# A change to a kernel

A Trainium2 kernel in Tile. Each change is traced through the code before it is run; then its result is given, and at the end why.

## The reference

~~~python
import numpy as np
def setup_inputs():
    m, k, n = 4096, 4096, 4096
    return {
        "a": np.random.randn(m, k).astype(np.float32),
        "b": np.random.randn(k, n).astype(np.float32),
        "bias": np.random.randn(n).astype(np.float32),
    }
def reference(a: np.ndarray, b: np.ndarray, bias: np.ndarray) -> np.ndarray:
    return np.tanh(np.matmul(a, b) + bias)
import numpy as _np_drawn
_drawn = setup_inputs
def setup_inputs():
    _np_drawn.random.seed(43460892)
    return _drawn()
~~~

## The kernel

This version passes the check below.

~~~python
from contextlib import ExitStack
import concourse.bass as bass
import concourse.tile as tile
from concourse import mybir
from concourse._compat import with_exitstack
from concourse.bass import ds
P = 128
QP = 32
NB = 512
NCW = 2 * NB
T = 16
TB = 4
TP = T // 2
G = 2
WARM = 8
fp32 = mybir.dt.float32
fp16 = mybir.dt.float16
ADD = mybir.AluOpType.add
SUB = mybir.AluOpType.subtract
MUL = mybir.AluOpType.mult
TANH = mybir.ActivationFunctionType.Tanh
COPY = mybir.ActivationFunctionType.Copy
PRODUCTS = {
    0: ("m2", "s2", "b11"),
    2: ("m5", "s5", "b22"),
    4: ("m3", "a11", "d3"),
    5: ("m1", "s1", "d1"),
    6: ("m4", "a22", "d4"),
    8: ("m6", "s6", "e6"),
    10: ("m7", "s7", "e7"),
}
SLOTS = 7
QUADS = ("a11", "a12", "a21", "a22")
AQ1 = [[f"{i}_{blk}" for i in ("d3", "d1", "d4", "e6")] for blk in (2, 3)]
SPILL = (
    [f"e7_{blk}" for blk in range(4)],
    [f"{i}_1" for i in ("d3", "d1", "d4", "e6")],
)
LAND = [f"{i}_0" for i in ("d3", "d1", "d4", "e6")]
@with_exitstack
def kernel_body(
    ctx: ExitStack,
    tc: tile.TileContext,
    a: bass.AP,
    b: bass.AP,
    bias: bass.AP,
    out: bass.AP,
):
    nc = tc.nc
    M, K = a.shape
    K2, N = b.shape
    assert (M, K, K2, N) == (4096, 4096, 4096, 4096)
    NC = N // NCW
    NP = M // (2 * P)
    KQ = K // 4
    singles = ctx.enter_context(tc.tile_pool(name="singles", bufs=1))
    bops = ctx.enter_context(tc.tile_pool(name="bops", bufs=1))
    quads = ctx.enter_context(tc.tile_pool(name="quads", bufs=2))
    sums = ctx.enter_context(tc.tile_pool(name="sums", bufs=3))
    wide = ctx.enter_context(tc.tile_pool(name="wide", bufs=8))
    temps = ctx.enter_context(tc.tile_pool(name="temps", bufs=2))
    outs = ctx.enter_context(tc.tile_pool(name="outs", bufs=3))
    psum = ctx.enter_context(tc.tile_pool(name="psum", bufs=1, space=bass.MemoryType.PSUM))
    dram = ctx.enter_context(tc.tile_pool(name="dram", bufs=1, space=bass.MemoryType.DRAM))
    ctx.enter_context(tc.manual_schedule())
    def tt(out_, in0, in1, op):
        nc.vector.tensor_tensor(out=out_, in0=in0, in1=in1, op=op)
    zeros = singles.tile([P, NB], fp16, name="zeros")
    ident = singles.tile([P, P], fp16, name="ident")
    scratch = [dram.tile([P, 4, T, P], fp16, name=f"scratch_{i}") for i in range(NP)]
    def bank(n, s, what):
        two = items[n][2] is not None
        if what == "z":
            return banks[4 + 2 * (n % 2) + (s if two else 0)]
        return banks[(0 if what == "d" else 2) + (s if two else n % 2)]
    items = []
    for c in range(NC):
        order = list(range(NP)) if c % 2 == 0 else list(range(NP - 1, -1, -1))
        duo = tuple(order[:2])
        if c > 0:
            items += [(c, duo, 0, True), (c, duo, 1, True)]
        items += [(c, (i,), None, False) for i in order[2 if c else 2 * G:-2]]
        duo = tuple(reversed(order[-2:]))
        if c < NC - 1:
            items += [(c, duo, 0, False), (c, duo, 1, False)]
        else:
            items += [(c, (i,), None, False) for i in order[-2:]]
    early = {*range(2 * G + 1, NP - 2, 2), NP - 2, NP - 1}
    def again(n):
        return items[n][3]
    def stays(n):
        return n + 2 < len(items) and items[n + 2][3]
    def natural(n):
        c, pairs, part, _ = items[n]
        return not again(n) and (c == 0 or (c == 1 and pairs[0] not in early))
    def kept(n):
        c, pairs, part, _ = items[n]
        return natural(n) and (c == 1 or pairs[0] in early)
    nat, aset = {}, {}
    def load_nat(n, r):
        c, pairs, part, _ = items[n]
        for u in range(2):
            if part is None:
                if n == 0:
                    tl = bops.tile([P, 2, KQ], fp16, name="nat", tag=SPILL[1][2 * r + u])
                else:
                    tl = wide.tile([P, 2, KQ], fp16, name="nat", tag="wide")
                for q in (0, 2, 1, 3):
                    src = a[ds((2 * pairs[0] + r) * P + u * 2 * QP, 2 * QP), ds(q * KQ, KQ)]
                    nc.gpsimd.dma_start(
                        out=tl[ds(q * QP, QP), :, :],
                        in_=src.rearrange("(mb p) k -> p mb k", p=QP),
                    )
            else:
                tl = wide.tile([P, 4, 2, TP * QP], fp16, name="nat", tag="wide")
                for q in (0, 2, 1, 3):
                    for h in range(2):
                        k0 = q * KQ + h * T * QP + part * TP * QP
                        src = a[ds((2 * pairs[u] + r) * P, P), ds(k0, TP * QP)]
                        nc.gpsimd.dma_start(
                            out=tl[ds(q * QP, QP), :, h, :],
                            in_=src.rearrange("(mb p) k -> p mb k", p=QP),
                        )
            nat[n, r, u] = tl
    def quad(n, name):
        if name not in aset[n]:
            aset[n][name] = quads.tile([P, T, P], fp16, name=name, tag=name)
        return aset[n][name]
    def transpose(dst, src, h, t0):
        nt = src.shape[-1] // QP
        split = [(0, nt, "P mb (t x) -> P mb t x")]
        if h == 0 and t0 == 0:
            split = [(0, TB, "P mb (x t) -> P mb t x"), (TB, nt - TB, split[0][2])]
        for t, n, order in split:
            nc.vector.transpose(
                dst[:, ds(t, n), :].rearrange("P t (mb p) -> P mb t p", p=QP),
                src[:, :, ds(t * QP, n * QP)].rearrange(order, x=QP),
            )
    def turn(n, name, u):
        c, pairs, part, _ = items[n]
        r, h = int(name[1]) - 1, int(name[2]) - 1
        t0 = 0
        if part is None:
            src = nat[n, r, u][:, :, ds(h * T * QP, T * QP)]
            dst = quad(n, name)[:, :, ds(u * 2 * QP, 2 * QP)]
        else:
            t0 = part * TP
            src = nat[n, r, u][:, :, h, :]
            dst = quad(n, name)[:, ds(u * TP, TP), :]
        transpose(dst, src, h, t0)
    def stored(n, name):
        c, pairs, part, _ = items[n]
        i = QUADS.index(name)
        if part is None:
            return [(quad(n, name), scratch[pairs[0]][:, i, :, :])]
        return [
            (quad(n, name)[:, ds(s * TP, TP), :], scratch[p][:, i, ds(part * TP, TP), :])
            for s, p in enumerate(pairs)
        ]
    def keep(n, name):
        if kept(n):
            for here, there in stored(n, name):
                nc.sync.dma_start(out=there, in_=here)
    def fetch(n, name):
        for here, there in stored(n, name):
            nc.sync.dma_start(out=here, in_=there)
    def asum(n, name):
        s = aset[n]
        x, y = {
            "s2": ("a21", "a22"), "s5": ("a12", "a11"), "s1": ("a22", "a11"),
            "s6": ("a21", "a11"), "s7": ("a22", "a12"),
        }[name]
        over = {"s6": "a21", "s7": "a12"}.get(name)
        if over is None or stays(n):
            s[name] = sums.tile([P, T, P], fp16, name=name, tag="sum")
        else:
            s[name] = s[over]
        tt(s[name], s[x], s[y], SUB)
    bop, raw = {}, {}
    def new_bop(name, blk):
        bop[name, blk] = bops.tile([P, TB, NB], fp16, name=f"{name}_{blk}", tag=f"{name}_{blk}")
        return bop[name, blk]
    def load_b(dst, c, blk, h, j):
        off = b.offset + (h * T + blk * TB) * QP * N + c * NCW + j * NB
        dx, dt = (1, QP) if h or blk else (TB, 1)
        for q in (0, 2, 1, 3):
            src = bass.AP(
                tensor=b.tensor, offset=off + q * KQ * N, ap=[[dx * N, QP], [dt * N, TB], [1, NB]]
            )
            nc.gpsimd.dma_start(out=dst[ds(q * QP, QP)], in_=src)
    def load_raw(name, c, blk):
        raw[name, blk] = wide.tile([P, TB, NB], fp16, name=name, tag="wide")
        load_b(raw[name, blk], c, blk, *((0, 1) if name == "b12" else (1, 0)))
    def load_op(name, c, blk):
        load_b(new_bop(name, blk), c, blk, *((0, 0) if name == "b11" else (1, 1)))
    def bsum(name, blk):
        x, y, op = {
            "d3": ("b12", "b22", ADD), "d1": ("b11", "b22", SUB), "d4": ("b11", "b21", ADD),
            "e6": ("b11", "b12", ADD), "e7": ("b21", "b22", ADD),
        }[name]
        x, y = (bop[i, blk] if (i, blk) in bop else raw[i, blk] for i in (x, y))
        tt(new_bop(name, blk), x, y, op)
    def load_bias(c, queue=nc.sync):
        src = bias[ds(c * NCW, NCW)]
        queue.dma_start(
            out=bias_bc, in_=bass.AP(tensor=src.tensor, offset=src.offset, ap=[[0, P], *src.ap])
        )
    state, asides = {}, {}
    def last_product(n, left, right):
        c, (pair,), part, _ = items[n]
        st = state[n, 0]
        halves = (
            (st["v"], ds(0, NB // 2), nc.sync), (st["w"], ds(NB // 2, NB // 2), nc.scalar)
        )
        for to, half, queue in halves:
            for t in range(T):
                nc.tensor.matmul(
                    to[:, half], aset[n][left][:, t, :], bop[right, t // TB][:, t % TB, half],
                    start=False, stop=t == T - 1, skip_group_check=True,
                )
            o = new_out()
            nc.scalar.activation(o[:, half], to[:, half], TANH)
            queue.dma_start(
                out=out[ds((2 * pair + 1) * P, P), ds(c * NCW + NB + half.start, NB // 2)],
                in_=o[:, half],
            )
    def product(n, what, left, right):
        c, pairs, part, _ = items[n]
        for s, pair in enumerate(pairs):
            st = state.setdefault((n, s), {})
            where = {"m2": "z", "m5": "z", "m1": "z", "m7": "z", "m3": "c", "m4": "d", "m6": "v"}[what]
            st[where] = bank(n, s, where)
            ts_ = range(T) if part is None else range(TP)
            for i, t in enumerate(ts_):
                at = aset[n][left][:, t + s * TP, :]
                tb = t if part is None else part * TP + t
                bt = bop[right, tb // TB][:, tb % TB, :]
                nc.tensor.matmul(
                    st[where], at, bt,
                    start=what == "m2" and i == 0, stop=i == len(ts_) - 1,
                    skip_group_check=True,
                )
            after(n, s, what, st)
    def store(o, pair, r, c, j):
        nc.sync.dma_start(
            out=out[ds((2 * pair + r) * P, P), ds(c * NCW + j * NB, NB)], in_=o
        )
    def new_out():
        return outs.tile([P, NB], fp32, name="o", tag="o")
    def result(src, *where):
        o = new_out()
        nc.scalar.activation(o, src, TANH)
        store(o, *where)
    def after(n, s, what, st):
        c, pairs, part, _ = items[n]
        pair = pairs[s]
        first, last = part in (None, 0), part in (None, 1)
        if what == "m2":
            add21 = bias_bc[:, :NB] if first else asides[pair][0]
            add12 = bias_bc[:, NB:] if first else asides[pair][1]
            st["d"] = bank(n, s, "d")
            tt(st["d"], st["z"], add21, ADD)
            st["s"] = temps.tile([P, NB], fp32, name="s", tag="sc")
            tt(st["s"], st["z"], add12, SUB)
        elif what == "m5":
            st["c"] = bank(n, s, "c")
            tt(st["c"], st["z"], st["s"], SUB)
        elif what == "m3":
            if last:
                st["cs"] = temps.tile([P, NB], fp32, name="cs", tag="sc")
                nc.scalar.copy(st["cs"], st["c"])
                if not first:
                    tt(st["cs"], st["cs"], asides[pair][2], ADD)
                result(st["c"], pair, 0, c, 1)
            else:
                asides[pair] = [
                    tl[:, i]
                    for tl in (wide.tile([P, 2, NB], fp32, name="aside", tag="wide") for _ in range(2))
                    for i in range(2)
                ]
                nc.scalar.copy(asides[pair][1], st["c"])
        elif what == "m1":
            if last:
                st["v"] = bank(n, s, "v")
                if n < len(items) - 1:
                    tt(st["v"], st["cs"], st["z"], SUB)
                else:
                    st["w"] = bank(n - 1, s, "z")
                    for to, half in ((st["v"], ds(0, NB // 2)), (st["w"], ds(NB // 2, NB // 2))):
                        tt(to[:, half], st["cs"][:, half], st["z"][:, half], SUB)
            else:
                st["v"] = bank(n, s, "v")
                nc.scalar.activation(st["v"], st["z"], COPY, scale=-1.0)
        elif what == "m4":
            if last:
                st["ds"] = temps.tile([P, NB], fp32, name="ds", tag="ds")
                nc.scalar.copy(st["ds"], st["d"])
                if not first:
                    tt(st["ds"], st["ds"], asides[pair][3], ADD)
                result(st["d"], pair, 1, c, 0)
            else:
                nc.scalar.copy(asides[pair][0], st["d"])
        elif what == "m6":
            if last:
                result(st["v"], pair, 1, c, 1)
            else:
                nc.scalar.copy(asides[pair][2], st["v"])
        else:
            if last:
                o = new_out()
                tt(o, st["ds"], st["z"], SUB)
                nc.scalar.activation(o, o, TANH)
                store(o, pair, 0, c, 0)
            else:
                nc.scalar.activation(asides[pair][3], st["z"], COPY, scale=-1.0)
    work = {}
    def at_slot(slot, f, *args):
        work.setdefault(slot, []).append((f, args))
    def prepare(n):
        s0 = SLOTS * (n - 1)
        if again(n):
            at_slot(s0, lambda: aset[n].update((i, aset[n - 2][i]) for i in QUADS))
        elif natural(n):
            at_slot(s0 - 7, load_nat, n, 1)
            at_slot(s0 - 4, load_nat, n, 0)
            turns = (("a22", (0, 0)), ("a21", (2, 2)), ("a11", (3, 4)), ("a12", (5, 5)))
            if n == 1:
                turns = (("a22", (1, 1)), *turns[1:])
            for name, at in turns if n else ():
                for u in range(2):
                    at_slot(s0 + at[u], turn, n, name, u)
                at_slot(s0 + at[1], keep, n, name)
            for names, slot in ((("a21", "a22"), -4), (("a11", "a12"), -2)) if n == 0 else ():
                for u in range(2):
                    for name in names:
                        at_slot(slot, turn, n, name, u)
                    if u == 0 and slot == -4:
                        at_slot(slot, bsum, "e7", 3)
        else:
            for name, at in (("a22", 0), ("a21", 1), ("a11", 2), ("a12", 4)):
                at_slot(s0 + at, fetch, n, name)
        late = stays(n)
        at_slot(s0 + 4, asum, n, "s2")
        at_slot(s0 + 6, asum, n, "s5")
        at_slot(s0 + 9, asum, n, "s1")
        end_ = n == len(items) - 1
        at_slot(s0 + (12 if late else 13 if end_ else 8 if n else 11), asum, n, "s6")
        at_slot(s0 + (15 if late else 12 if end_ else 13), asum, n, "s7")
    def change(c, part, n):
        s0 = SLOTS * n
        blks = (2 * part, 2 * part + 1)
        for i, blk in enumerate(blks):
            at_slot(s0 + 1, load_op, "b11", c, blk)
            at_slot(s0 + 3, load_op, "b22", c, blk)
            at_slot(s0 + (4 if part else -3), load_raw, "b12", c, blk)
            at_slot(s0 + (8 if part else -2), load_raw, "b21", c, blk)
            s1 = s0 + 2 * part + i
            at_slot(s1 + 8, bsum, "d3", blk)
            at_slot(s1 + 9, bsum, "e6", blk)
            at_slot(s1 + 11, bsum, "d1", blk)
            at_slot(s1 + 12, bsum, "d4", blk)
            at_slot(s1 + 13, bsum, "e7", blk)
    mb = {}
    def opening_b(names, blk):
        for name in names:
            if name in ("b11", "b22"):
                load_op(name, 0, blk)
            else:
                load_raw(name, 0, blk)
    def right(kt, j):
        h, t = divmod(kt, T)
        name = f"b{h + 1}{j + 1}"
        return (bop if h == j else raw)[name, t // TB][:, t % TB, :]
    def mm(m, j, kt, start=False, stop=False):
        h, t = divmod(kt, T)
        nc.tensor.matmul(
            mb[m % 4, j], aq[m, h][:, t, :], right(kt, j),
            start=start, stop=stop, skip_group_check=True,
        )
    def across(ms, j, k0, k1):
        for kt in range(k0, k1):
            for m in ms:
                mm(m, j, kt)
    def down(m, j, k0, k1, fresh=False, stop=False):
        for kt in range(k0, k1):
            mm(m, j, kt, fresh and kt == k0, stop and kt == k1 - 1)
    rows4 = [(m, j) for m in range(4) for j in range(2)]
    byhalf = [(m, j) for j in range(2) for m in range(4)]
    bytwos = [(m + r, j) for m in (0, 2) for j in range(2) for r in range(2)]
    swapped = [(m, j) for m in (1, 0, 3, 2) for j in range(2)]
    H1 = (2, 3, 0, 1)
    PLACE = (0, 1, 3, 2)
    g0, g1 = range(4), range(4, 8)
    aq = {}
    for m in g0:
        for h in range(2):
            name = f"a{m % 2 + 1}{h + 1}"
            aq[m, h] = quads.tile([P, T, P], fp16, name=f"o{name}", tag=name)
    for m in g1:
        for h in range(2):
            aq[m, h] = bops.tile([P, T, P], fp16, name="ao", tag=AQ1[h][m - 4])
    spill = {}
    def new_spill(g):
        for i, tag in enumerate(SPILL[g]):
            tl = bops.tile([P, 2, NB], fp32, name="spill", tag=tag)
            for j in range(2):
                spill[4 * g + i, j] = tl[:, j]
    def put_aside(m, j):
        nc.scalar.copy(spill[m, j], mb[m % 4, j])
    def add_bias(m, j, to):
        tt(to, spill[m, j], bias_bc[:, ds(j * NB, NB)], ADD)
    landed = {}
    def land(key, m, k0, nk, tag, nrow=1):
        h, t0 = divmod(k0, T)
        pool = {"sum": sums, "bias": singles}.get(tag, bops)
        tl = pool.tile([P, 4 * nrow, nk * QP], fp16, name="land", tag=tag)
        for q in (0, 2, 1, 3):
            src = a[ds(m * P, nrow * P), ds(q * KQ + h * T * QP + t0 * QP, nk * QP)]
            nc.gpsimd.dma_start(
                out=tl[ds(q * QP, QP)], in_=src.rearrange("(mb p) k -> p mb k", p=QP)
            )
        landed[key] = (tl, m, k0, nk)
    def turn_in(key, r=0):
        tl, m, k0, nk = landed[key]
        h, t0 = divmod(k0, T)
        transpose(aq[m + r, h][:, ds(t0, nk), :], tl[:, ds(4 * r, 4), :], h, t0)
    nc.vector.memset(zeros, 0.0)
    nc.vector.memset(ident, 1.0)
    def fill(n, w):
        ps = psum.tile([P, NB], fp32, name="warm", tag="ps_0")
        for i in range(n):
            nc.tensor.matmul(
                ps[:, ds(0, w)], zeros[:, :P], zeros[:, :w], start=i == 0, stop=i == n - 1
            )
    fill(WARM, NB)
    first = sums.tile([P, 4, 4, TB * QP], fp16, name="first", tag="sum")
    coarse = bops.tile([P, 4, TB * QP], fp32, name="coarse", tag=SPILL[1][0])
    for m in g0:
        src = a[ds(m * P, P), :].rearrange("p (q k) -> p q k", q=4)[:, :, ds(0, TB * QP)]
        if m == 0:
            nc.sync.dma_start(out=coarse, in_=src)
        else:
            nc.gpsimd.dma_start(out=first[:, m], in_=src)
        if m == 1:
            nc.gpsimd.affine_select(
                out=ident, in_=ident, compare_op=mybir.AluOpType.is_equal, fill=0.0,
                base=0, pattern=[[-1, P]], channel_multiplier=1,
            )
    opening_b(("b11", "b12"), 0)
    land(("g1a", 0), 4, 0, TP, "sum", 2)
    land(("g1a", 1), 6, 0, TP, "sum", 2)
    opening_b(("b11", "b12"), 1)
    land("g0b", 0, TB, TB, "bias", 4)
    land(("g0x", 0), 0, TP, TP, LAND[1], 2)
    land(("g0x", 1), 2, TP, TP, LAND[2], 2)
    opening_b(("b11", "b12"), 2)
    opening_b(("b11", "b12"), 3)
    def turn_first(m, copy):
        if m == 0:
            copy(first[:, m], coarse)
        tp = psum.tile([P, TB, P], fp16, name="tp", tag=f"ps_{4 + m}")
        for t in range(TB):
            nc.tensor.transpose(tp[:, t, :], first[:, m, :].rearrange("P q (x t) -> P t (q x)", t=TB)[:, t], ident)
        for t in range(0, TB, 2):
            copy(aq[m, 0][:, ds(t, 2), :], tp[:, ds(t, 2), :])
    def turn_pair(key):
        for r in range(2):
            turn_in(key, r)
    new_spill(0)
    turn_first(0, nc.vector.tensor_copy)
    fill(3, NB)
    turn_first(1, nc.scalar.copy)
    fill(3, NB)
    turn_first(2, nc.vector.tensor_copy)
    fill(2, NB)
    turn_first(3, nc.scalar.copy)
    fill(19, NB)
    turn_pair(("g1a", 0))
    turn_pair(("g1a", 1))
    for m, j in byhalf:
        i = 2 * PLACE[m] + j
        mb[m, j] = psum.tile([P, NB], fp32, name=f"ps_{i}", tag=f"ps_{i}")
        down(m, j, 0, TB, True, stop=True)
        put_aside(m, j)
    banks = [mb[PLACE[i // 2], i % 2] for i in range(8)]
    new_spill(1)
    for m, j in bytwos:
        down(4 + m, j, 0, TB, True)
    for m in g0:
        turn_in("g0b", m)
    bias_bc = singles.tile([P, NCW], fp32, name="bias_bc", tag="bias")
    load_bias(0, nc.gpsimd)
    land(("g1x", 0), 4, TP, TP, LAND[3], 2)
    land(("g1x", 1), 6, TP, TP, "sum", 2)
    land(("g1y", 0), 4, T + TP, TP, "sum", 2)
    land(("g1y", 1), 6, T + TP, TP, "sum", 2)
    for blk in H1[:2]:
        opening_b(("b21", "b22"), blk)
    land(("g1z", 0), 4, T, TP, LAND[0], 2)
    for m, j in byhalf:
        if m == 0:
            across(g1, j, TB, TP - 2)
        down(4 + m, j, TP - 2, TP, stop=True)
        put_aside(4 + m, j)
        nc.vector.tensor_copy(mb[m, j], spill[m, j])
    for m, j in byhalf:
        down(m, j, TB, TP)
    turn_pair(("g0x", 0))
    turn_pair(("g0x", 1))
    land(("g1z", 1), 6, T, TP, LAND[1], 2)
    for blk in H1[2:]:
        opening_b(("b21", "b22"), blk)
    for k0, k1 in ((TP, TP + TB), (TP + TB, T - 2)):
        for j in range(2):
            across(g0, j, k0, k1)
    turn_pair(("g1x", 0))
    for m, j in rows4:
        down(m, j, T - 2, T, stop=True)
        if m == 2 and j == 0:
            turn_pair(("g1x", 1))
        if j == 0:
            tl = quads.tile([P, 2, NB], fp32, name="spill", tag=f"a{m % 2 + 1}1")
            spill[m, 0], spill[m, 1] = tl[:, 0], tl[:, 1]
        put_aside(m, j)
        add_bias(4 + m, j, mb[m, j])
    rest = [outs, temps, outs, temps, outs, temps, temps]
    tags = ["o", "ds", "o", "ds", "o", "sc", "sc"]
    ended = [0]
    def end(m, j):
        i = ended[0] % len(rest)
        ended[0] += 1
        o = rest[i].tile([P, NB], fp32, name="o", tag=tags[i])
        nc.scalar.activation(o, mb[m % 4, j], TANH)
        store(o, m // 2, m % 2, 0, j)
    def second_visit(slot):
        if slot < -14:
            for m, j in bytwos[2 * (slot + 18):][:2]:
                down(4 + m, j, TP, T)
        elif slot < -8:
            i, j = divmod(slot + 14, 2)
            across(g1, j, T + H1[i] * TB, T + (H1[i] + 1) * TB)
        elif slot < -6:
            for m, j in swapped[4 * (slot + 8):][:4]:
                down(4 + m, j, T + H1[3] * TB, T + (H1[3] + 1) * TB, stop=True)
                end(4 + m, j)
                nc.scalar.copy(mb[m, j], spill[m, j])
        elif slot < 0 or slot in (1, 3):
            m, j = swapped[slot + 6 if slot < 0 else 6 + slot // 2]
            down(m, j, T, 2 * T, stop=True)
            end(m, j)
    for key, slots in (("g1y", (-18, -17)), ("g1z", (-13, -12))):
        for p in range(2):
            at_slot(slots[p], turn_pair, (key, p))
    for i, m in enumerate((1, 0, 3, 2)):
        at_slot(-15, land, ("g0c", m), m, T, T, "sum" if i else LAND[3])
        at_slot((-8, -6, -5, -4)[i], turn_in, ("g0c", m))
    for i, (m, j) in enumerate(rows4):
        at_slot(-14 + i // 3, add_bias, m, j, spill[m, j])
    for slot, name, blk in (
        (-12, "d3", 2), (-12, "d1", 2), (-11, "d4", 2), (-11, "e6", 2), (-11, "e7", 2),
        (-10, "d3", 0), (-10, "d1", 0), (-10, "d4", 0), (-9, "e7", 0), (-9, "e7", 1),
        (-6, "e6", 0), (-5, "d3", 3), (-5, "d1", 3), (-4, "d4", 3), (-4, "e6", 3),
        (1, "d3", 1), (3, "d1", 1), (4, "d4", 1), (6, "e6", 1),
    ):
        at_slot(slot, bsum, name, blk)
    for n in range(len(items)):
        aset[n] = {}
        prepare(n)
    for c in range(1, NC):
        n = next(n for n in range(len(items)) if items[n][0] == c)
        change(c, 0, n - 2)
        change(c, 1, n - 1)
        at_slot(SLOTS * (n - 1) + 3, load_bias, c)
    for slot in range(-18, SLOTS * len(items) + 4):
        for f, args in work.get(slot, ()):
            f(*args)
        second_visit(slot)
        for pos, p in PRODUCTS.items():
            n, r = divmod(slot - pos, SLOTS)
            if r == 0 and 0 <= n < len(items):
                if n < len(items) - 1 or p[0] not in ("m6", "m7"):
                    product(n, *p)
                elif p[0] == "m6":
                    product(n, *PRODUCTS[10])
                else:
                    last_product(n, *PRODUCTS[8][1:])
_INS = ['a', 'b', 'bias']
_OUTS = [((4096, 4096), 'float32')]
def kernel(**inputs):
    import numpy as _np
    import concourse.bacc as _bacc
    import concourse.tile as _tile
    from concourse import mybir as _mybir
    from concourse.bass_utils import run_bass_kernel_spmd as _run
    nc = _bacc.Bacc("TRN2", target_bir_lowering=False, num_devices=1)
    arrays, args = {}, []
    for name in _INS:
        a = _np.ascontiguousarray(inputs[name])
        if a.dtype.kind in "iu":
            a = a.astype(_np.int64)
        arrays[f"in_{name}_dram"] = a
        args.append(nc.dram_tensor(f"in_{name}_dram", a.shape, _mybir.dt.from_np(a.dtype), kind="ExternalInput").ap())
    for i, (shape, dtype) in enumerate(_OUTS):
        dt = _mybir.dt.from_np(_np.dtype(dtype))
        args.append(nc.dram_tensor(f"out_{i}_dram", shape, dt, kind="ExternalOutput").ap())
    with _tile.TileContext(nc) as tc:
        kernel_body(tc, *args)
    r = _run(nc, [arrays], core_ids=[0])
    got = tuple(r.results[0][f"out_{i}_dram"] for i in range(len(_OUTS)))
    return got[0]
~~~

## The check

Each version is built for the chip and then run in the instruction-level simulator with its race detector on. The run must end, and the outputs must be finite and agree with the reference within bounds. A version can fail by a data race, a semaphore race, a deadlock, NaN or inf, wrong values, a read of memory that it has not written, or a refusal by the build. The simulator fills memory that was never written with NaN and refuses most reads of bytes that still belong to an earlier tile. Tile gives a tile its slot at its first write; tiles of one tag take their slots in the order in which the code first writes them, while other ready work may be reordered; a deadlock over slots is found when the kernel is built.

## Change 1, to the kernel above

~~~diff
--- before.py
+++ after.py
@@ -36,7 +36,7 @@
     [f"e7_{blk}" for blk in range(4)],
     [f"{i}_1" for i in ("d3", "d1", "d4", "e6")],
 )
-LAND = [f"{i}_0" for i in ("d3", "d1", "d4", "e6")]
+LAND = [f"{i}_0" for i in ("d3", "d1", "d4")]
 @with_exitstack
 def kernel_body(
     ctx: ExitStack,
@@ -177,8 +177,12 @@
             s[name] = s[over]
         tt(s[name], s[x], s[y], SUB)
     bop, raw = {}, {}
+    side = bops.tile([P, TB, NCW], fp16, name="side", tag="side")
     def new_bop(name, blk):
-        bop[name, blk] = bops.tile([P, TB, NB], fp16, name=f"{name}_{blk}", tag=f"{name}_{blk}")
+        if blk == 0 and name in ("b11", "e6"):
+            bop[name, blk] = side[:, :, ds(0 if name == "b11" else NB, NB)]
+        else:
+            bop[name, blk] = bops.tile([P, TB, NB], fp16, name=f"{name}_{blk}", tag=f"{name}_{blk}")
         return bop[name, blk]
     def load_b(dst, c, blk, h, j):
         off = b.offset + (h * T + blk * TB) * QP * N + c * NCW + j * NB
@@ -446,7 +450,15 @@
                 out=ident, in_=ident, compare_op=mybir.AluOpType.is_equal, fill=0.0,
                 base=0, pattern=[[-1, P]], channel_multiplier=1,
             )
-    opening_b(("b11", "b12"), 0)
+    new_bop("b11", 0)
+    raw["b12", 0] = side[:, :, ds(NB, NB)]
+    for t in range(0, TB, 2):
+        for q in (0, 2, 1, 3):
+            src = bass.AP(
+                tensor=b.tensor, offset=b.offset + (q * KQ + t) * N,
+                ap=[[TB * N, QP], [N, 2], [1, NCW]],
+            )
+            nc.gpsimd.dma_start(out=side[ds(q * QP, QP), ds(t, 2), :], in_=src)
     land(("g1a", 0), 4, 0, TP, "sum", 2)
     land(("g1a", 1), 6, 0, TP, "sum", 2)
     opening_b(("b11", "b12"), 1)
@@ -474,13 +486,15 @@
     turn_first(2, nc.vector.tensor_copy)
     fill(2, NB)
     turn_first(3, nc.scalar.copy)
-    fill(19, NB)
+    fill(10, NB)
     turn_pair(("g1a", 0))
     turn_pair(("g1a", 1))
-    for m, j in byhalf:
+    for m, j in rows4:
         i = 2 * PLACE[m] + j
         mb[m, j] = psum.tile([P, NB], fp32, name=f"ps_{i}", tag=f"ps_{i}")
-        down(m, j, 0, TB, True, stop=True)
+        down(m, j, 0, 2, True)
+    for m, j in bytwos:
+        down(m, j, 2, TB, stop=True)
         put_aside(m, j)
     banks = [mb[PLACE[i // 2], i % 2] for i in range(8)]
     new_spill(1)
@@ -490,7 +504,7 @@
         turn_in("g0b", m)
     bias_bc = singles.tile([P, NCW], fp32, name="bias_bc", tag="bias")
     load_bias(0, nc.gpsimd)
-    land(("g1x", 0), 4, TP, TP, LAND[3], 2)
+    land(("g1x", 0), 4, TP, TP, LAND[0], 2)
     land(("g1x", 1), 6, TP, TP, "sum", 2)
     land(("g1y", 0), 4, T + TP, TP, "sum", 2)
     land(("g1y", 1), 6, T + TP, TP, "sum", 2)
@@ -552,7 +566,7 @@
         for p in range(2):
             at_slot(slots[p], turn_pair, (key, p))
     for i, m in enumerate((1, 0, 3, 2)):
-        at_slot(-15, land, ("g0c", m), m, T, T, "sum" if i else LAND[3])
+        at_slot(-15, land, ("g0c", m), m, T, T, "sum" if i else LAND[2])
         at_slot((-8, -6, -5, -4)[i], turn_in, ("g0c", m))
     for i, (m, j) in enumerate(rows4):
         at_slot(-14 + i // 3, add_bias, m, j, spill[m, j])
~~~

### Trace

1. Hunks, in order.
 - `LAND` loses `e6_0`, leaving `d3_0`, `d1_0`, `d4_0`.
 - A `side` tile [P, 4, 1024] fp16 (pool `bops`, tag `side`) appears. `new_bop` maps ("b11", 0) to its columns 0..511 and ("e6", 0) to columns 512..1023.
 - The opening load of b11/b12 block 0 becomes eight gpsimd DMAs into `side`. `raw["b12", 0]` becomes the right half instead of a `wide` tile.
 - `fill(19, NB)` becomes `fill(10, NB)`. The first matmuls become a pass over kt 0..1 in `rows4` order, then kt 2..3 in `bytwos` order with `put_aside`.
 - `("g1x", 0)` lands in `LAND[0]` (`d3_0`) instead of `e6_0`.
 - `("g0c", 1)` lands in `LAND[2]` (`d4_0`) instead of `e6_0`.

2. Space. Tags `b11_0` and `e6_0` were 4*512*2 = 4096 bytes each per partition, and both vanish, since only `new_bop` and `LAND[3]` made them. `side` is 4*1024*2 = 8192. The pool's total is unchanged.

3. Does the new load put the right rows in `side`? For q and t in {0, 2}, the source starts at row q*1024 + t, steps 4 rows per partition, takes 2 adjacent rows and 1024 columns. So partition x, index t holds row q*1024 + 4x + t. `load_b` with h = 0, blk = 0 uses `dx, dt = (TB, 1)`, giving the same row. Columns 0..511 are b11 and 512..1023 are b12 for c = 0. The cast from fp32 to fp16 needs SWDGE, as the Trainium skill's DMA page says, and `nc.gpsimd.dma_start` is that path. All four q and both t are written, so 128 partitions and 4 indices are covered before any matmul reads them.

4. The e6 half shares bytes with `raw["b12", 0]`. At slot -6, `bsum("e6", 0)` evaluates x = left half and y = right half first, then `new_bop` returns the right half as output. That is an exact in-place add, with each element read at the address where it is written. Other readers of b12 block 0 are `bsum("d3", 0)` at slot -10 and matmuls with j = 1, kt 0..3, all in the opening. All stand earlier in the code, and Tile orders the write after them. For c = 1, `load_raw` makes a fresh `wide` tile for b12, so the right half is e6's alone from then on. b11 block 0 reloads the left half in place; its readers are earlier accesses of the same tile and are tracked. No wrong value arises here.

5. The split first matmuls. `rows4` gives (0,0), (0,1), ..., (3,1); each takes a bank `ps_{2*PLACE[m]+j}`: m = 0 gives 0 and 1, m = 2 gives 6 and 7, m = 3 gives 4 and 5. Each runs kt 0 with start and kt 1. Then `bytwos` visits (0,0), (1,0), (0,1), (1,1), (2,0), ... with kt 2 and 3, without start. Eight groups are open, but in eight different banks, so no `first_mm` clears another's bits (the PSUM page's zero region is one bank). All eight get `put_aside`, and `spill[0..3]` comes from `new_spill(0)` beforehand. The following `new_spill(1)` block starts afresh with `fresh=True`, after the copy of the same bank. Sound. The shorter `fill` only alters timing.

6. `wide` has 8 slots. The opening formerly put 4 b12 and 4 b21 tiles there; now there are 3 and 4. The rotation loosens by one, so no new wait is added.

7. `("g1x", 0)` in `d3_0`. The next tile of this tag is `("g1z", 0)` in `LAND[0]`, whose DMA now waits on the gpsimd queue for `turn_pair(("g1x", 0))`. Is that turn reachable? On the vector queue it follows the g0b turns, the `tensor_copy` reloads and the two g0x turns. Their inputs landed before g1z on gpsimd. The matmuls up to there have kt < 16, so they need only b11/b12, loaded earlier. b21/b22 of `H1[2:]` sit behind the stalled DMA, but their first uses, in the `bsum` calls from slot -10 on and in `second_visit` with h = 1, are after the turn. It stalls, then moves on. Next in `d3_0` is `bsum("d3", 0)` at slot -10, after g1z 0's turn at slot -13. Closed.

8. `("g0c", 1)` in `d4_0`. The tag's first three tiles in order of first write:
 - `("g0x", 1)`, released by `turn_pair(("g0x", 1))` in the opening.
 - `("g0c", 1)`, first written at slot -15, since i = 0 gives m = 1 and `LAND[2]`. Its only reader is `turn_in`, placed at `(-8, -6, -5, -4)[0]`, slot -8.
 - The operand `d4_0`, made by `new_bop` inside `(-10, "d4", 0)`, slot -10.
 The pool has `bufs=1`. So the `tensor_tensor` of slot -10 needs the slot that the transposes of slot -8 release.

9. Which engine runs each? `tt` is `nc.vector.tensor_tensor`, and `turn_in` calls `nc.vector.transpose`. Both are on VectorE, whose queue the Trainium skill's PSUM page calls strict FIFO. The slot loop runs -10 before -8, so the add stands ahead of the transpose that would free its slot. The add waits on a release behind it in its own queue.

10. Could the transpose be moved ahead? By data alone it depends only on the landed DMA and on `aq[1, 1]`, so free reordering might rescue it. But `ctx.enter_context(tc.manual_schedule())` names a hand-written order, and the code is laid out for that: in the earlier text the tile used `e6_0`, whose operand is made at slot -6, after the turn at -8. The definition of `manual_schedule` is not in the printed lines, which leaves a small doubt. The diff does not touch the `bsum` slot list, so d4 block 0 stays at -10.

11. Remaining places. The other g0c lands use tag `sum` as before. No `LAND[3]` reference is left, so no index error occurs. `LAND[1]` holds g0x 0, then g1z 1 (turned at -12), then `d1` at -10, in good order.

12. Weighing. The loads, the aliasing and the banks hold. The one fault is the order over tag `d4_0`: first write of the operand at slot -10, release of its predecessor at slot -8, same engine, one buffer. It is independent of timing. The forecast is a slot deadlock reported while the kernel is being built, before any value is computed.

Verdict before the run: it deadlocks (chance of passing: 5 in 100).

### Result

The version deadlocked.

~~~text
DeadlockException: Deadlock detected!
Tile d4_0_792 (needed by I-793, InstTensorTensor from kernel.py::67) is waiting for a slot of tag 'd4_0' (without tag= or offset=, a tile's tag is its name) of pool 'bops' (bufs=1); all of that tag's slots are held by land_646.
Tile nat_965 (needed by I-966, InstDMACopy from kernel.py::110) is waiting for a slot of tag 'wide' of pool 'wide' (bufs=8); all of that tag's slots are held by b12_159, b12_194, b21_372, b21_382, b21_486, b21_496, nat_863, nat_868.
If the tiles on a line above must be live at the same time, raise bufs= for their tag or give some of them another tag.
  line 620, in kernel: with _tile.TileContext(nc) as tc:
~~~

## Trying a fix

Steps 8 and 9 found it: land_646 is ("g0c", 1) in `d4_0`, and I-793 is the VectorE add for that tag's operand. nat_965 is one of load_nat(1, 0)'s two `wide` tiles; b12_194, likely block 3, keeps its slot because the e6 sum stands behind the add.

~~~diff
--- before.py
+++ after.py
@@ -573,6 +573,6 @@
     for slot, name, blk in (
         (-12, "d3", 2), (-12, "d1", 2), (-11, "d4", 2), (-11, "e6", 2), (-11, "e7", 2),
-        (-10, "d3", 0), (-10, "d1", 0), (-10, "d4", 0), (-9, "e7", 0), (-9, "e7", 1),
-        (-6, "e6", 0), (-5, "d3", 3), (-5, "d1", 3), (-4, "d4", 3), (-4, "e6", 3),
+        (-10, "d3", 0), (-10, "d1", 0), (-9, "e7", 0), (-9, "e7", 1),
+        (-6, "d4", 0), (-6, "e6", 0), (-5, "d3", 3), (-5, "d1", 3), (-4, "d4", 3), (-4, "e6", 3),
         (1, "d3", 1), (3, "d1", 1), (4, "d4", 1), (6, "e6", 1),
     ):
~~~

At slot -6 the add follows the transposes of slot -8, so `d4_0` is free. Its first reader is product m4 of item 0 at slot 6. The sum keeps b21 block 0 longer, but matmuls read that tile until slot 1 anyway, so no `wide` slot is released later. No space is added. The left half of `side` stays b11. The remaining risk is a fault in the aliasing or the split opening that the deadlock hid. Chance of passing: 88 in 100.

The patched version passed the check.

The patched version passed, which confirms the forecast: no fault in the aliasing or the split opening lay behind the deadlock. It was not run on a chip. The patch cures the fault for the check and keeps every part of the change. It gives up the earlier place of one sum, now four slots later among the VectorE work. Landing `("g0c", 1)` in `LAND[1]` instead would need `(-10, "d1", 0)` moved likewise.

## Why change 1 failed

A tag with one buffer passes to its next tile only when the last use of the earlier tile has run. Where one engine runs both and its written order is kept, that use must therefore precede the next tile's first write.

Before the change the landing used `e6_0`, whose operand comes at `(-6, "e6", 0)`, after the turn at slot -8. The change moved the landing to `d4_0` and left `(-10, "d4", 0)` where it was.

On a chip. The build stops while the instructions are being ordered, so no program exists and nothing reaches a chip.

The trace in hindsight. The trace's verdict was right, and steps 8 and 9 decided it. Step 10 rested on unseen behaviour: the definition of `manual_schedule` is not printed, and the trace left open whether the transpose could be moved ahead. The result settles that it was not. Step 6 saw "no new wait" for `wide`; the `wide` line in the message does not contradict it, being a consequence of the stalled add. The passes over `side`, the banks and the in-place `e6` add hold in the patched version too, where the d4 sum stands just before that add.

To carry over. When a change moves a tile to another single-buffer tag, compare the place of its last use with the place at which the tag's next tile is first written. If one engine runs both in its written order, the last use must come first; if two engines run them, check that the wait for the slot closes no cycle of waits. Check the tag's previous tile against the moved tile in the same way.
